# A change to a kernel

A Trainium2 kernel in raw Bass. Each change is traced through the code before it is run; then its result is given, and at the end why.

## The inputs

From the reference program:

~~~python
D_MODEL = 1024
BATCH = 1
SEQ = 256
DEPTH = 2
CHUNK = 64
Q_BLOCK = 128
PLE_DIM = 256
D_FF = 2816
CONV_DIM = 512
CONV_GROUPS = 8
CONV_K = 3
N_HEADS = 8
NOPE_DIM = 128
ROPE_DIM = 64
V_DIM = 128
Q_LORA = 384
KV_LORA = 256
ROPE_THETA = 10000.0
EPS = 1e-6
QK_DIM = NOPE_DIM + ROPE_DIM
ATTN_SCALE = QK_DIM ** -0.5
IN_SPLITS = (CONV_DIM, CONV_DIM, CONV_DIM, Q_LORA, KV_LORA, ROPE_DIM, D_MODEL, D_MODEL)
IN_COLS = sum(IN_SPLITS)
GLA_HEADS = 4
GLA_DK = D_MODEL // 2 // GLA_HEADS
GLA_DV = D_MODEL // GLA_HEADS
GLA_GATE_RANK = 16
GLA_TAU = 16.0
GLA_CHUNK = 64
NSA_HEADS = 16
NSA_GROUPS = 4
NSA_HPG = NSA_HEADS // NSA_GROUPS
NSA_HEAD_DIM = D_MODEL // NSA_HEADS
CMP_BLOCK = 32
CMP_STRIDE = 16
CMP_HIDDEN = 256
SLC_BLOCK = 64
SLC_TOP_N = 16
WINDOW = 512
ROPE_THETA_2 = 500000.0
ROT_DIM = NSA_HEAD_DIM // 4
N_EXPERTS = 16
N_EXPERT_GROUPS = 4
EXPERTS_PER_GROUP = N_EXPERTS // N_EXPERT_GROUPS
TOP_K = 2
D_FF_EXPERT = D_MODEL // 4
DN_ALPHA = (2 * DEPTH) ** 0.25
def setup_inputs(seed=0):
    out = dict(first_inputs(seed))
    for name, value in second_inputs(seed + 1).items():
        if name != "x":
            out[name + "_2"] = value
    return out
def setup_inputs(seed=0):
    import zlib
    import numpy as np
    out = dict(_drawn_inputs(seed))
    spreads = {}
    factors = {'nsa_cmp_pe_2': 2.721}
    for name, (base, spread) in spreads.items():
        noise = np.random.default_rng([zlib.crc32(name.encode()), seed]).standard_normal(out[name].shape)
        drawn = base * np.exp(spread * noise) if base else spread * noise
        out[name] = __import__('jax').numpy.asarray(drawn.astype(out[name].dtype))
    for name, factor in factors.items():
        out[name] = (out[name] * factor).astype(out[name].dtype)
    return out
~~~

## The kernel

This version passes the check below. Parts that the changes do not touch are left out, as marked.

~~~python
import math
from contextlib import ExitStack, contextmanager
import numpy as np
import concourse.bass as bass
from concourse import mybir
F32 = mybir.dt.float32
F32R = mybir.dt.float32r
BF16 = mybir.dt.bfloat16
I32 = mybir.dt.int32
ALU = mybir.AluOpType
ACT = mybir.ActivationFunctionType
AX = mybir.AxisListType
P = 128
T = 256
# ... lines 15 to 20 left out
QL, KVL, ROPE, NOPE, VD, NH = 384, 256, 64, 128, 128, 8
# ... lines 22 to 43 left out
MOE_ORDER = ([(0, 0), (0, 1)] + [(n - (part == 2), part) for n in range(1, TILES) for part in range(3)]
# ... lines 45 to 61 left out
def moe_raws(first):
    ring = [(first + i) % SLOTS for i in range(SLOTS)]
# ... lines 64 to 79 left out
def score_masks():
    p = np.arange(P)
    q = np.concatenate([np.broadcast_to(p[:, None], (P, P)), np.broadcast_to(P + p[:, None], (P, T))], 1)
    k = np.concatenate([np.broadcast_to(p[None], (P, P)), np.broadcast_to(np.arange(T)[None], (P, T))], 1)
    return np.concatenate([np.where(k // CHUNK <= q // CHUNK, 0.0, NEG), np.where(k <= q, 0.0, NEG)],
                          1).astype(np.float32)
def constants():
# ... lines 87 to 123 left out
    put("lower", np.broadcast_to(lower[None], (P, EG, EG)))
    put("earlier", p[:, None] < p[None])
    put("carry", np.broadcast_to(np.tile(np.arange(EG) > 0, TT)[None], (P, TT * EG)))
    put("group", np.broadcast_to(np.arange(EG)[None], (P, EG)))
# ... lines 128 to 145 left out
def weight_stream(a):
    units = []
    for l in range(DEPTH):
# ... lines 149 to 160 left out
        r1 = uq[:, :, NOPE:NOPE + half].reshape(QL, -1)
        r2 = uq[:, :, NOPE + half:].reshape(QL, -1)
        units += [unit(np.concatenate([r1, r2], 1)), unit(nope[:, :512]), unit(nope[:, 512:])]
# ... lines 164 to 195 left out
def small_operands(a):
# ... lines 197 to 217 left out
    put("b_router", np.broadcast_to(a["moe_b_router_2"][None], (P, NE)))
# ... lines 219 to 243 left out
        before = dict(self.count)
# ... lines 245 to 252 left out
def two_blocks(nc, per_trip, stream, consts, masks, smalls, x_in, p_in, pos_in, out):
    n_units = stream.shape[0]
    with ExitStack() as ctx:
# ... lines 256 to 263 left out
        x32 = sb("x32", [P, KD, T])
# ... lines 265 to 287 left out
        raws = [raw[:, s, :] for s in range(SLOTS)] + [x32[:].rearrange("p k t -> p (k t)")]
# ... lines 289 to 312 left out
        def by_block(part, kind):
            flat = part[:].rearrange("p k t -> p (k t)")
# ... lines 315 to 329 left out
        q_rot = view(10252, 4, T)
        k_rot = view(11276, 2, T)
        cos1 = view(13324, T)
        sin1 = view(13580, T)
# ... lines 334 to 338 left out
        merged = x32
        rope_a, rope_b = side, act_gate
# ... lines 341 to 378 left out
        n_tok = x32[:].rearrange("p k t -> p (k t)").rearrange("p (a d) -> p a d", a=TT)
# ... lines 380 to 418 left out
        unit_done = sem("unit_done")
# ... lines 420 to 494 left out
        def _(sp):
            seen = Seen("sp", per_trip)
            n = DEPTH * LAYER_COLS
            for dst, src in ((sml[:, 0:n], smalls[:, 0:n]), (h[:], x_in)):
                sp.dma_start(dst, src).then_inc(stream_in, 16)
# ... lines 500 to 506 left out
            def experts(at):
                order = moe_raws(ring[0] % SLOTS)
                fetched = seen.at(lo_done)
                for u, (n, part) in enumerate(MOE_ORDER):
                    r = order[u]
                    earlier = [v for v in range(u) if order[v] == r]
                    if n == EG and part == 0:
# ... lines 514 to 525 left out
                    if run in (0, EG):
                        source = at + 3 * (EG * min(run, EG - 1) + e) + part
                    else:
                        source = groups[run - 1] * (3 * EG) + (at + 3 * e + part)
# ... lines 530 to 553 left out
        def _(pool):
# ... lines 555 to 564 left out
            for dst, src in ((sml[:, n:], smalls[:, n:]), (masks32, masks), (pos1, pos_in), (p_all, p_in)):
                pool.dma_start(dst, src).then_inc(inputs_in, 16)
# ... lines 567 to 580 left out
            pool.tensor_tensor(x32[:], nsa_q, const("cosk").unsqueeze(1).broadcast_to([P, KD, T]),
                               ALU.mult).then_inc(queries_by_cos, 1)
            for kind in range(2):
                pool.wait_ge(keys_copied, kind + 1)
                pool.tensor_tensor(x32[:, 2 * kind:2 * kind + 2, :], nsa_k32[:, kind],
                                   const("cosk").unsqueeze(1).broadcast_to([P, 2, T]),
# ... lines 587 to 590 left out
            for i in range(KD):
                pool.wait_ge(parts_ready, i + 1)
                parts = nsa_parts[:, i % 2].rearrange("p (x b d) -> p x b d", b=2, d=DH)
                pool.tensor_tensor(nsa_sum[:, i % 2].rearrange("p (x d) -> p x d", d=DH), parts[:, :, 0, :],
                                   parts[:, :, 1, :], ALU.add).then_inc(summed, 1)
            copy_runs(1)
        @block.scalar
        def _(act):
# ... lines 599 to 601 left out
            def step(ins):
                ins.then_inc(act_step, 1)
                act.wait_ge(act_step, seen.more(act_step))
# ... lines 605 to 619 left out
            def split_x(pieces, src, hi, to=0):
                for a, b in pieces:
                    act.wait_ge(x32_ready, seen.more(x32_ready))
                    act.activation(hi[:, to + a:to + b, :], src[:, a:b, :], ACT.Copy).then_inc(xh_ready, 1)
# ... lines 624 to 638 left out
            def squares(src=h, n=KD, to=x32):
                act.activation(to[:, 0:n, :], src[:, 0:n, :], ACT.Square).then_inc(sq_ready, 1)
# ... lines 641 to 680 left out
            def units(n, after=None):
                for j in range(n):
                    split_hi()
                    done = seen.more(unit_done, tag="result")
                    if after is not None:
                        act.wait_ge(unit_done, done)
                        after(j)
            def feed_forward(label, trips, hid_to=y_hi):
                def trip(first):
                    split_hi()
                    if first:
# ... lines 692 to 698 left out
                    if not first:
# ... lines 700 to 781 left out
            with seen.loop(act, "layers", DEPTH) as l:
# ... lines 783 to 790 left out
                squares(kv_c, 2, x32[:, 3:5, :])
                act.wait_ge(for_act, seen.more(for_act))
                act.activation(sin1, trig_x[:, 0, :], ACT.Sin)
                act.activation(cos1, trig_x[:, 1, :], ACT.Sin).then_inc(act_out, 1)
# ... lines 795 to 801 left out
                split_x([(0, 3)], q_c, y_hi, to=4)
# ... lines 803 to 865 left out
            split_x(PIECES, x32, y_hi)
# ... lines 867 to 926 left out
        def _(dve):
# ... lines 928 to 930 left out
            def step(ins):
                ins.then_inc(dve_step, 1)
                dve.wait_ge(dve_step, seen.more(dve_step))
            def mark(signal):
                dve.drain().then_inc(signal, 1)
            def settle():
                dve.drain()
            moe_ring = []
            def split_lo():
                s = ring[0] % SLOTS
                ring[0] += 1
                if moe_ring:
                    r = moe_ring.pop(0)
                    dve.wait_ge(hi_done, seen.more(hi_done, 2))
                    dve.tensor_tensor(w_lo[:, s, :], raws[r], w_hi[:, s, :], ALU.subtract).then_inc(lo_done, 2)
                    return
                for c in UNIT_HALVES:
                    dve.wait_ge(hi_done, seen.more(hi_done))
                    dve.tensor_tensor(w_lo[:, s, c], raw[:, s, c], w_hi[:, s, c], ALU.subtract).then_inc(lo_done, 1)
            def split_x(pieces, src, hi, lo, to=0):
                for a, b in pieces:
                    dve.wait_ge(xh_ready, seen.more(xh_ready))
                    dve.tensor_tensor(lo[:, to + a:to + b, :], src[:, a:b, :], hi[:, to + a:to + b, :],
                                      ALU.subtract).then_inc(x_ready, 1)
            def operand_lo(j, gains, to):
                dve.wait_ge(xh_ready, seen.more(xh_ready))
                hi, lo = to
                for k in (2 * j, 2 * j + 1):
                    ins = dve.scalar_tensor_tensor(lo[:, k, :], h[:, k, :], gains[:, k:k + 1], hi[:, k, :],
                                                   ALU.mult, ALU.subtract)
                ins.then_inc(x_ready, 1)
            def fold_squares():
                dve.wait_ge(sq_ready, seen.more(sq_ready))
                step(dve.tensor_tensor(x32[:, 0:4, :], x32[:, 0:4, :], x32[:, 4:8, :], ALU.add))
                dve.tensor_tensor(x32[:, 0:2, :], x32[:, 0:2, :], x32[:, 2:4, :], ALU.add).then_inc(folded, 1)
            def wait_rstd():
                dve.wait_ge(rstd_ready, seen.more(rstd_ready))
            def times_rstd(dst, src, n=2):
                return dve.tensor_tensor(dst, src, rstd[:].unsqueeze(1).broadcast_to([P, n, T]), ALU.mult)
# ... lines 970 to 972 left out
            def token_norm(i, z, banks, chunks, split=False):
                settle()
# ... lines 975 to 980 left out
                for tt in range(TT):
                    dve.tensor_scalar(normal(tt, 0), z(tt, 0), tok_mv[:, tt, 0:1], tok_rstd[:, tt:tt + 1],
                                      ALU.subtract, ALU.mult).then_inc(first_normal, 1)
                g, b = small("ln_g"), small("ln_b")
                for pair_of in (0, 2):
                    dve.wait_ge(turned, seen.more(turned))
                    seen.more(turned)
                    for k in (2 * pair_of, 2 * pair_of + 1):
                        c = i * KD + k
                        ins = dve.tensor_scalar(h[:, k, :], banks[pair_of][:, (k % 2) * T:(k % 2) * T + T],
                                                g[:, c:c + 1], b[:, c:c + 1], ALU.mult, ALU.add)
                    ins.then_inc(even_normed, 1)
                if split:
                    settle()
                    split_x(PIECES, h, x_hi, x_lo)
            def units(n, after, early=False):
                for j in range(n):
                    late_split = early and j == n - 1
                    if not late_split:
                        split_lo()
                    done = seen.more(unit_done, tag="result")
                    if after is not None:
                        settle()
                        dve.wait_ge(unit_done, done)
                        ins = after(j)
                        if ins is not None:
                            ins.then_inc(evac, 1)
                    if late_split:
                        split_lo()
            def feed_forward(label, trips, hid=(y_hi, y_lo), after=None):
                def trip(first):
                    split_lo()
                    settle()
                    if first:
# ... lines 1015 to 1022 left out
                    if not first:
# ... lines 1024 to 1026 left out
                    dve.tensor_tensor(hid[1][:, 0:2, :], side[:], hid[0][:, 0:2, :],
                                      ALU.subtract).then_inc(hid_ready, 1)
# ... lines 1029 to 1032 left out
                settle()
                for b in range(4):
# ... lines 1035 to 1040 left out
                    dve.scalar_tensor_tensor(hb, db, 0.5, hb, ALU.mult, ALU.add).then_inc(norm_in, 1)
# ... lines 1042 to 1044 left out
            def copy_to(dst, width=2):
                return lambda j: dve.tensor_copy(dst[:, 2 * j:2 * j + width, :], pair(j % 4)[:, 0:width, :])
            def attention(items, scale, probs):
                for t in range(items + 5):
                    if 0 <= t - 5:
                        i = t - 5
                        dve.wait_ge(xh_ready, seen.more(xh_ready))
                        dve.tensor_tensor(y_lo[:, i, :], psd[:, 2 + i % 2, 0:T], y_hi[:, i, :],
                                          ALU.subtract).then_inc(o_done, 1)
# ... lines 1054 to 1074 left out
            settle()
# ... lines 1076 to 1078 left out
            split_lo()
            fold_squares()
            with seen.loop(dve, "layers", DEPTH) as l:
                settle()
                dve.tensor_copy(cur[:], sml[:, bass.ds(l * LAYER_COLS, LAYER_COLS)])
                dve.tensor_copy(gain_in[:], sml[:, bass.ds(l * LAYER_COLS + LAYER_COLS, KD)])
                feed_forward("ffn1", FF_TRIPS, after=(gain("mix"), (x_hi, x_lo)))
                fold_squares()
                low_rank = [(q_c[:, 0:2, :], 2), (q_c[:, 2:3, :], 1), (kv_c, 2), (k_r[:, 0:1, :], 1)]
                first, second = slice(0, P // 2), slice(P // 2, P)
                def low(j):
                    if j == 0:
                        wait_rstd()
                        dve.wait_ge(pool_ready, 1)
                    dst, n = low_rank[j]
                    if j == 3:
                        for to, part in ((second, first), (first, second)):
                            dve.tensor_tensor(k_r[to, 1, :], pair(j)[part, 0, :], rstd[part], ALU.mult)
                    return times_rstd(dst, pair(j)[:, 0:n, :], n)
                units(4, low)
                mark(low_in)
                angle = rope_a[:, 0, :]
                step(dve.tensor_copy(angle, pos1))
                step(dve.tensor_scalar(angle, angle, const("inv_freq"), None, ALU.mult))
                magic = 1.5 * 2.0 ** 23
                for i, turn in enumerate((0.0, 0.25)):
                    ins = dve.tensor_scalar(trig_n[:, i, :], angle, 1.0 / (2.0 * PI), turn, ALU.mult, ALU.add)
                step(ins)
                step(dve.tensor_scalar(trig_n, trig_n, magic, None, ALU.add))
                step(dve.tensor_scalar(trig_n, trig_n, -magic, None, ALU.add))
                src = angle.unsqueeze(1).broadcast_to([P, 2, T])
                for part in TURN_PARTS:
                    step(dve.scalar_tensor_tensor(trig_x, trig_n, -part, src, ALU.mult, ALU.add))
                    src = trig_x
                step(dve.tensor_scalar(trig_x[:, 1, :], trig_x[:, 1, :], 0.5 * PI, None, ALU.add))
                dve.tensor_scalar(trig_x, trig_x, 3.1415925, -3.1415925, ALU.min, ALU.max).then_inc(for_act, 1)
                dve.memset(conv_z[:, :, 0:2], 0.0)
                units(2, lambda j: times_rstd(conv_c[:, 2 * j:2 * j + 2, :], pair(j)))
                seen.more(sq_ready, 2)
                settle()
                wait_rstd()
                for src, gains, i, n in ((q_c, gain("qn"), 0, 3), (kv_c, gain("kvn"), 1, 2)):
                    for k in range(n):
                        ins = dve.scalar_tensor_tensor(src[:, k, :], src[:, k, :], gains[:, k:k + 1],
                                                       rstd_low[:, i, :], ALU.mult, ALU.mult)
                    ins.then_inc(x32_ready, 1)
                def times_c(j):
                    c, z = conv_c[:, 2 * j:2 * j + 2, :], conv_z[:, 2 * j:2 * j + 2, 2:T + 2]
                    step(dve.tensor_tensor(z, pair(2 + j), c, ALU.mult))
                    return times_rstd(z, z)
                units(2, times_c)
                settle()
                taps = gain("conv")
                for tap in range(3):
                    for k in range(4):
                        w = taps[:, 3 * k + tap:3 * k + tap + 1]
                        z = conv_z[:, k, tap:tap + T]
                        if tap == 0:
                            ins = dve.tensor_scalar(conv_c[:, k, :], z, w, None, ALU.mult)
                        else:
                            ins = dve.scalar_tensor_tensor(conv_c[:, k, :], z, w, conv_c[:, k, :],
                                                           ALU.mult, ALU.add)
                    step(ins)
                def times_b(j):
                    c = conv_c[:, 2 * j:2 * j + 2, :]
                    step(dve.tensor_tensor(c, pair(j), c, ALU.mult))
                    return times_rstd(c, c)
                units(2, times_b)
                split_x([(0, 3)], q_c, y_hi, y_lo, to=4)
                split_x([(0, 2)], kv_c, y_hi, y_lo)
                units(4, lambda j: times_rstd(g_conv[:, 2 * j:2 * j + 2, :], pair((2 + j) % 4)))
                mark(for_act)
                dve.wait_ge(act_out, seen.more(act_out))
                dve.tensor_tensor(rope_a[:, 0, :], k_r[:, 0, :], cos1, ALU.mult)
                step(dve.tensor_tensor(rope_a[:, 1, :], k_r[:, 1, :], sin1, ALU.mult))
                for j, combined in enumerate((ALU.subtract, ALU.subtract, ALU.add, ALU.add)):
                    r = slice(32 * j, 32 * j + 32)
                    ins = dve.tensor_tensor(k_rot[r, j % 2, :], rope_a[r, 0, :], rope_a[r, 1, :], combined)
                step(ins)
                units(4, lambda j: times_rstd(g_mla[:, 2 * j:2 * j + 2, :], pair((2 + j) % 4)))
# ... lines 1159 to 1181 stand in the diff
                attention(NH, SCALE, probs1)
                units(1, lambda j: dve.tensor_tensor(merged[:, 4:8, :], four(1), g_conv[:, 4:8, :], ALU.mult))
                def merge(j):
                    m = merged[:, 2 * j:2 * j + 2, :]
                    step(dve.tensor_tensor(side[:], pair(j), g_mla[:, 2 * j:2 * j + 2, :], ALU.mult))
                    dve.tensor_tensor(m, m, side[:], ALU.add).then_inc(x32_ready, 1)
                    if j > 0:
                        split_x([PIECES[j - 1]], merged, x_hi, x_lo)
                units(4, merge, early=True)
                split_x([PIECES[3]], merged, x_hi, x_lo)
                def residual(j):
                    hj = h[:, 2 * j:2 * j + 2, :]
                    dve.tensor_tensor(hj, hj, pair(j), ALU.add).then_inc(norm_in, 1)
                    if j > 0:
                        operand_lo(j - 1, gain("ffn2"), (y_hi, y_lo))
                units(4, residual, early=True)
                operand_lo(3, gain("ffn2"), (y_hi, y_lo))
                fold_squares()
                dve.wait_ge(act_out, seen.more(act_out))
                dve.tensor_tensor(x_lo[:, 6:8, :], p_all[:, bass.ds(l * 2, 2), :], x_hi[:, 6:8, :],
                                  ALU.subtract).then_inc(x_ready, 1)
                feed_forward("ffn2", FF_TRIPS, (x_hi, x_lo), after=(gain("ple"), (y_hi, y_lo)))
                units(2, None)
                fold_squares()
                seen.more(gate_out, 2)
                def add_embedding(j):
                    hj, gj, pj = (t[:, 2 * j:2 * j + 2, :] for t in (h, g_conv, g_mla))
                    dve.wait_ge(gate_out, seen.more(gate_out))
                    step(dve.tensor_tensor(gj, gj, pj, ALU.mult))
                    dve.tensor_tensor(hj, hj, gj, ALU.add).then_inc(norm_in, 1)
                split_lo()
                settle()
                wait_rstd()
                for j in range(4):
                    dve.wait_ge(unit_done, seen.more(unit_done, tag="result"))
                    times_rstd(g_conv[:, 2 * j:2 * j + 2, :], pair(j)).then_inc(for_act, 1)
                    if j > 0:
                        add_embedding(j - 1)
                    if j > 1:
                        operand_lo(j - 2, gain_in, (x_hi, x_lo))
                    if j < 3:
                        split_lo()
                add_embedding(3)
                operand_lo(2, gain_in, (x_hi, x_lo))
                operand_lo(3, gain_in, (x_hi, x_lo))
                fold_squares()
            split_lo()
            settle()
            wait_rstd()
            dve.wait_ge(unit_done, seen.more(unit_done, tag="result"))
            times_rstd(gla_q[:, 0:2, :], pair(0)).then_inc(evac, 1)
            g = small("final")
            for k in range(KD):
                ins = dve.scalar_tensor_tensor(h[:, k, :], h[:, k, :], g[:, k:k + 1], rstd[:], ALU.mult, ALU.mult)
            ins.then_inc(h_scaled, 1)
            dve.memset(gla_carry, 1.0)
            units(1, lambda j: times_rstd(gla_q[:, 2:4, :], pair(1)))
            step(dve.memset(gla_carry.rearrange("p h (n c) -> p (h n) c", c=CHUNK)[:, :, 0:1], 0.0))
            dve.wait_ge(pe_out, seen.more(pe_out))
            dve.tensor_copy(gla_low[0:GRANK, :], psd[0:GRANK, 0, 0:T]).then_inc(for_pe, 1)
            units(1, lambda j: times_rstd(gla_k[:, 0:2, :], pair(2)))
            dve.wait_ge(pe_out, seen.more(pe_out))
            for tt in range(TT):
                dve.tensor_copy(rms_by_token[:, tt:tt + 1], psd[:, 3, tt * P:tt * P + 1])
            for i in range(GH):
                dve.tensor_scalar(gla_z[:, i, :], psd[:, 1 + i // 2, (i % 2) * T:(i % 2) * T + T],
                                  small("b_gate")[:, i:i + 1], None, ALU.add)
            mark(for_act)
            units(1, lambda j: times_rstd(gla_k[:, 2:4, :], pair(3)), early=True)
            dve.wait_ge(act_out, seen.more(act_out))
            step(dve.scalar_tensor_tensor(gla_z, gla_z, 0.0, gla_t, ALU.min, ALU.subtract))
            flat = "p h t -> p (h t)"
            step(dve.tensor_tensor_scan(gla_b.rearrange(flat), gla_carry.rearrange(flat),
                                        gla_z.rearrange(flat), 0.0, ALU.mult, ALU.add))
            by_chunk = "p h (n c) -> p (h n) c"
            b_c = gla_b.rearrange(by_chunk, c=CHUNK)
            n_c = GH * T // CHUNK
            dve.tensor_tensor(gla_t.rearrange(by_chunk, c=CHUNK),
                              b_c[:, :, CHUNK - 1:CHUNK].broadcast_to([P, n_c, CHUNK]), b_c,
                              ALU.subtract).then_inc(for_act, 1)
# ... lines 1262 to 1277 left out
            settle()
# ... lines 1279 to 1286 left out
            keep = const("same_chunk").bitcast(I32).unsqueeze(1).broadcast_to([P, 4, P])
# ... lines 1288 to 1291 left out
            def gate_scaled_to(j):
                dst = gla_r[:, 2 * j:2 * j + 2, :]
                times_rstd(dst, pair(j)).then_inc(r_scaled, 1)
            for i in range(GH):
# ... lines 1296 to 1301 left out
                for n in (1, 2):
                    decay = gla_eb[:, i, (n + 1) * CHUNK - 1:(n + 1) * CHUNK]
                    ins = dve.scalar_tensor_tensor(gla_state[:, i, n, :], gla_state[:, i, n - 1, :], decay,
                                                   kv[n], ALU.mult, ALU.add)
# ... lines 1306 to 1310 left out
            for i in range(GH):
                dve.wait_ge(head_squared, i + 1)
                dve.tensor_tensor(x32[:, 2 * i:2 * i + 2, :], pair(i), gla_r[:, 2 * i:2 * i + 2, :],
                                  ALU.mult).then_inc(heads_read, 1)
            settle()
            wait_rstd()
            for i, piece in enumerate(PIECES):
                for k in range(*piece):
                    ins = dve.scalar_tensor_tensor(x32[:, k, :], x32[:, k, :], small("gla_g")[:, k % 2:k % 2 + 1],
                                                   gla_rs[:, i, :], ALU.mult, ALU.mult)
                ins.then_inc(x32_ready, 1)
                if i > 0:
                    split_x([PIECES[i - 1]], x32, y_hi, y_lo)
            split_x([PIECES[3]], x32, y_hi, y_lo)
# ... lines 1325 to 1330 left out
            def beats(score, n_x, rank):
                def at(t, mine):
                    v = t[:, 0:n_x * EG].rearrange("p (x e) -> p x e", e=EG)
                    v = v.unsqueeze(3) if mine else v.unsqueeze(2)
                    return v.broadcast_to([P, n_x, EG, EG])
# ... lines 1336 to 1339 left out
                lower = const("lower").bitcast(I32).unsqueeze(1).broadcast_to([P, n_x, EG * EG])
                gt3, ge3 = (t[:, full].rearrange("p (x m) -> p x m", m=EG * EG) for t in (r_gt, r_ge))
                step(dve.copy_predicated(gt3, lower, ge3))
                step(dve.tensor_reduce(rank, r_gt[:, full].rearrange("p (x i) -> p x i", i=EG), AX.X, ALU.add))
            def moe(last):
                by_token = "p (a e) -> p a e"
                x_e = "p (x e) -> p x e"
                def tokens_lo(half):
                    c = slice(512 * half, 512 * half + 512)
                    for tt in range(TT):
                        dve.wait_ge(token_hi, seen.more(token_hi))
                        ins = dve.tensor_tensor(token_l[:, tt, c], token_banks[2 * half + tt],
                                                token_h[:, tt, c].bitcast(F32), ALU.subtract)
                    return ins
                def slots(j):
                    dve.wait_ge(slots_hi, seen.more(slots_hi))
                    ks = slice(2 * j, 2 * j + 2)
                    dve.tensor_tensor(slots_of[1][:, :, ks, :], psd_of(j).rearrange("p (k b s) -> p b k s", k=2, s=P),
                                      slots_of[0][:, :, ks, :].bitcast(F32), ALU.subtract).then_inc(slots_lo, 1)
# ... lines 1359 to 1363 left out
                def hidden_lo(n):
                    dve.wait_ge(moe_hid_hi, seen.more(moe_hid_hi))
                    dve.tensor_tensor(hid_l[:, n % 2], psa[:, 2 + n % 2, 0:SIDE].rearrange("p (k s) -> p k s", k=2),
                                      hid_h[:, n % 2].bitcast(F32), ALU.subtract).then_inc(moe_hid_lo, 1)
                def out_lo(b):
                    for half in range(2):
                        c = slice(512 * half, 512 * half + 512)
                        dve.wait_ge(moe_out_hi, seen.more(moe_out_hi))
                        dve.tensor_tensor(y_l[:, b, c], psd[:, 2 * b + half, :], y_h[:, b, c].bitcast(F32),
                                          ALU.subtract).then_inc(moe_out_lo, 1)
                moe_ring.extend(moe_raws(ring[0] % SLOTS)[3:])
                dve.wait_ge(scores_ready, seen.more(scores_ready))
                bias = small("b_router").unsqueeze(1).broadcast_to([P, TT, NE])
                step(dve.tensor_tensor(r_b.rearrange(by_token, a=TT), r_s.rearrange(by_token, a=TT), bias, ALU.add))
                beats(r_b, TT * NE // EG, r_rank)
                step(dve.scalar_tensor_tensor(r_tmp, r_rank, 2.0, r_b, ALU.is_lt, ALU.mult))
                step(dve.tensor_reduce(r_grp, r_tmp.rearrange(x_e, e=EG), AX.X, ALU.add))
# ... lines 1381 to 1383 left out
                dve.tensor_tensor_scan(r_upto, const("carry"), r_win, 0.0, ALU.mult, ALU.add).then_inc(counted, 1)
# ... lines 1385 to 1388 left out
                step(dve.tensor_reduce(r_at, r_slot.rearrange(by_token, a=TT), AX.X, ALU.add))
# ... lines 1390 to 1397 left out
                step(dve.tensor_tensor(r_which, const("group")[:, 1:EG], r_second, ALU.subtract))
# ... lines 1399 to 1402 left out
                step(dve.tensor_tensor(r_sel.rearrange(x_e, e=EG), r_sel.rearrange(x_e, e=EG),
                                       r_win.unsqueeze(2).broadcast_to([P, TT * EG, EG]), ALU.mult))
                step(dve.tensor_tensor(r_sel, r_sel, r_s, ALU.mult))
                step(dve.tensor_reduce(r_den, r_sel.rearrange(by_token, a=TT), AX.X, ALU.add))
                step(dve.reciprocal(r_den, r_den))
                dve.tensor_tensor(r_tmp.rearrange(by_token, a=TT), r_sel.rearrange(by_token, a=TT),
                                  r_den.unsqueeze(2).broadcast_to([P, TT, NE]), ALU.mult).then_inc(gates_ready, 1)
# ... lines 1410 to 1412 left out
                dve.copy_predicated(slot_gates[:, 1:EG, :], r_second.bitcast(I32).unsqueeze(2).broadcast_to(
# ... lines 1414 to 1435 left out
            def shifted(kind):
                dst = nsa_c32[:, kind].rearrange("p (q s) t -> p q s t", s=2)
                src = pair(kind)
                low, high = slice(0, DH), slice(DH, P)
                dve.tensor_copy(dst[low, :, 0, :], src[low])
                dve.tensor_copy(dst[high, :, 0, 0:T - 1], src[low, :, 1:T])
                dve.tensor_copy(dst[low, :, 1, :], src[high])
                return dve.tensor_copy(dst[high, :, 1, 0:T - 1], src[high, :, 1:T])
# ... lines 1444 to 1446 left out
            def block_low(a):
                dve.wait_ge(xh_ready, seen.more(xh_ready))
                for i0 in (0, 8):
                    lo, hi = (by_block(part, a)[:, i0:i0 + 8, 0:60].rearrange("p i (c g) -> p i c g", g=NG)
                              for part in (y_lo, y_hi))
                    dve.tensor_tensor(lo, block_tokens(a, i0), hi, ALU.subtract)
                dve.tensor_tensor(by_block(y_lo, a)[:, :, 60:62], pe_both, by_block(y_hi, a)[:, :, 60:62],
                                  ALU.subtract).then_inc(x_ready, 1)
# ... lines 1455 to 1468 left out
            step(dve.tensor_tensor(nsa_q, psd[:].rearrange("p a (b t) -> p (a b) t", b=2),
                                   const("sink").unsqueeze(1).broadcast_to([P, KD, T]), ALU.mult))
            step(dve.tensor_tensor(nsa_q, nsa_q, x32[:], ALU.add))
# ... lines 1472 to 1480 left out
            dve.tensor_tensor(seen_gate.rearrange(by_head, a=TT), g_c[:, :, :, 0],
                              const("any_key").unsqueeze(2).broadcast_to([P, TT, NHEADS]), ALU.mult)
# ... lines 1483 to 1488 left out
            dve.tensor_tensor(nsa_hid, hid[:, :, 0:60], stats[:, 32:36].unsqueeze(2).broadcast_to([P, 4, 60]),
                              ALU.add).then_inc(for_act, 1)
            dve.wait_ge(act_out, seen.more(act_out))
            dve.wait_ge(pads_zeroed, 1)
            for k in range(2):
                src = nsa_hid[:, 2 + k, :].rearrange("p (c g) -> p g c", g=NG).unsqueeze(2)
                ins = dve.tensor_copy(nsa_hidr[:, k].rearrange("p g (r c) -> p g r c", r=4)[:, :, :, 0:NCMP],
                                      src.broadcast_to([P, NG, 4, NCMP]))
# ... lines 1497 to 1504 left out
            for half in range(2):
                r = slice(half * DH, (half + 1) * DH)
                three = "p (c q s) -> p s q c"
                dve.tensor_tensor(nsa_kc[r, :, half, 0:NCMP], nsa_kcm[r, 0:60].rearrange(three, q=2, s=2)[:, half],
                                  nsa_kct[r, 0:60].rearrange(three, q=2, s=2)[:, half], ALU.add)
# ... lines 1510 to 1515 left out
            def rope_keys(kind, dst, products):
                keys, tmp = nsa_k32[:, kind], x32[:, 2 * kind:2 * kind + 2, :]
                dve.wait_ge(keys_by_cos, kind + 1)
                step(dve.tensor_tensor(keys, products, const("sink").unsqueeze(1).broadcast_to([P, 2, T]), ALU.mult))
                for half in range(2):
                    r = slice(half * DH, (half + 1) * DH)
                    dve.tensor_tensor(dst[r, :, half, :], keys[r], tmp[r], ALU.add)
            dve.wait_ge(pe_out, seen.more(pe_out, 3))
            cm = const("cmask").rearrange("p (a c) -> p a c", a=TT)[:, :, 0:16].unsqueeze(2)
            step(dve.tensor_tensor(nsa_s, psd[:, 0, :].rearrange("p (a h c) -> p a h c", a=TT, c=16),
                                   cm.broadcast_to([P, TT, NHEADS, 16]), ALU.add))
# ... lines 1527 to 1530 left out
            dve.tensor_tensor(rows_s, rows_s, top.unsqueeze(2).broadcast_to([P, nrow, 16]),
                              ALU.subtract).then_inc(for_act, 1)
            rope_keys(0, nsa_ks, pair(3))
            dve.wait_ge(act_out, seen.more(act_out))
            step(dve.tensor_reduce(total, rows_p, AX.X, ALU.add))
            step(dve.reciprocal(share, total))
            step(dve.tensor_tensor(share, share, seen_gate, ALU.mult))
            dve.tensor_tensor(nsa_rows.rearrange("p a h c -> p (a h) c")[:, :, 0:16], rows_p,
                              share.unsqueeze(2).broadcast_to([P, nrow, 16]), ALU.mult).then_inc(for_pe, 1)
# ... lines 1540 to 1547 left out
            for t in range(items + 8):
                if t >= 11 and (t - 11) % 4 == 0:
                    i = (t - 11) // 4
                    dve.wait_ge(xh_ready, seen.more(xh_ready))
                    dve.tensor_tensor(y_lo[:, i, :], psa[:, 3, 0:T], y_hi[:, i, :], ALU.subtract).then_inc(o_done, 1)
# ... lines 1553 to 1569 left out
                if t >= 7 and (t - 7) % 4 == 0 and t - 7 < items:
                    i = (t - 7) // 4
                    settle()
                    dve.wait_ge(pv_done, seen.more(pv_done))
                    dve.tensor_tensor(nsa_parts[:, i % 2].rearrange("p (x d) -> p x d", d=DH),
                                      psd[:, 2 + i % 2, :].rearrange("p (x d) -> p x d", d=DH),
                                      nsa_share[:, i % 2].unsqueeze(2).broadcast_to([P, 8, DH]),
# ... lines 1577 to 1584 left out
        def _(pe):
# ... lines 1586 to 1594 left out
            def settle(leave=0):
                while len(pending) > leave:
                    signal = pending.pop(0)
                    pe.wait_ge(signal, seen.more(signal))
            def product(out, w, x, first, last, weights_move=False):
                (wh, wl), (xh, xl) = w, x
                for n, (a, b) in enumerate(((wh, xh), (wh, xl), (wl, xh))):
                    lhs, rhs = (b, a) if weights_move else (a, b)
                    ins = pe.matmul(out, lhs, rhs, start=first and n == 0, stop=last and n == 2,
# ... lines 1604 to 1607 left out
            def columns(outs, nk, x, k0=0, first_wait=(), ready=x_ready):
                s = take()
                n = len(outs)
                for j, out in enumerate(outs):
# ... lines 1612 to 1621 left out
            def dense(n, nk, blocks, operand, signal=evac, first_wait=(), k0=0, bank=0,
                      acc=psa, ready=x_ready):
                banks = max(1, blocks // 2)
                for j in range(n):
                    settle(4 // banks - 1)
# ... lines 1627 to 1641 left out
            def residual(out, tt, ks, first=False):
                for n, k in enumerate(ks):
                    pe.matmul(out[:, n * P:n * P + P], h[:, k, tt * P:tt * P + P], const("alpha_ident"),
                              start=first and n == 0, stop=False, skip_group_check=True)
            def projected_residual(bank):
                for tt in range(TT):
                    residual(psa[:, bank, tt * T:tt * T + T], tt, (2 * bank, 2 * bank + 1), first=tt == 0)
# ... lines 1649 to 1661 left out
            def token_norm(banks):
                keep_warm(12, banks[3])
                for half, ready in enumerate((first_normal, second_normal)):
# ... lines 1665 to 1671 left out
            def feed_forward(label, trips, operand=x, hid=y):
# ... lines 1673 to 1690 left out
                stat(psa[:, 3, 0:T], x32, 2, wait=folded)
# ... lines 1692 to 1702 left out
            def moe():
                tri, w = const("earlier"), small("w_router").rearrange("p (k e) -> p k e", k=KD)
                for j, piece in enumerate(PIECES):
# ... lines 1706 to 1725 left out
                for tt in range(TT):
                    upto = r_upto[:, tt * EG:tt * EG + EG - 1].unsqueeze(1).broadcast_to([P, TT + 1, EG - 1])
# ... lines 1728 to 1742 left out
                def gate_up(n, part):
                    s, b = take(), n // EG
                    for j in range(4):
                        k = 4 * part + j
# ... lines 1747 to 1754 left out
                def down(n):
# ... lines 1756 to 1758 left out
                    for half in range(2):
                        if run in (0, EG):
                            out = psd[:, 2 * (run // EG) + half, :]
                        else:
                            out = psd[:, bass.ds(second[run - 1] * 2 + half, 1), :]
# ... lines 1764 to 1798 left out
                for n in range(1, TILES):
# ... lines 1800 to 1802 left out
                    if n == 1:
                        pe.wait_ge(one_hot_copied, seen.more(one_hot_copied))
                        pe.wait_ge(group_known, seen.more(group_known))
                        second = [pe.value_load(second_block[0:1, run:run + 1], min_val=0, max_val=1)
# ... lines 1807 to 1826 left out
            def attention(items, mask, scores, lhs_v, probs, probs_t, meanwhile):
                def score(t):
                    out = psa[:, (t + 2) % 4, 0:384]
                    diagonal(out, mask)
                    for tt in range(TT):
                        keys = P * (tt + 1)
                        terms = scores(t, tt, keys)
                        for n, (a, b) in enumerate(terms):
# ... lines 1835 to 1851 left out
                for t in range(items + 3):
                    if t < items:
                        score(t)
                    if t == 2:
                        settle()
# ... lines 1857 to 1866 left out
            with seen.loop(pe, "layers", DEPTH):
                feed_forward("ffn1", FF_TRIPS)
                for j, n in enumerate((2, 1, 2, 1)):
                    dense(1, KD, n, x, first_wait=STARTS if j == 0 else (), bank=j)
                    if j == 0:
                        stat(psd[:, 3, 0:T], x32, 2, wait=folded)
                dense(2, KD, 2, x)
                seen.more(sq_ready)
                stat(psd[:, 0, 0:T], x32, 3, signal=None, wait=sq_ready)
                stat(psd[:, 0, T:2 * T], x32[:, 3:5, :], 2, wait=sq_ready)
# ... lines 1877 to 1879 left out
                settle(1)
# ... lines 1881 to 1883 left out
                settle(2)
                columns([block_of(b, psd) for b in range(KD)], 2, y)
                pending.append(act_evac)
                settle(1)
# ... lines 1888 to 1899 left out
                settle(1)
                rest = []
                def convolved(part):
                    if part == 0:
                        rest.append(take())
                    for j in ((0, 1), (2,), (3,))[part]:
# ... lines 1906 to 1909 left out
                    if part == 2:
                        ins.then_inc(unit_done, 1)
                        pending.append(evac)
                def mla_scores(t, tt, keys):
                    q = slice(tt * P, tt * P + P)
                    return [(q_n[:, t, q], keys_n[:, t, 0:keys]),
                            (q_rot[:, t // 2, q], k_rot[:, t % 2, 0:keys])]
# ... lines 1917 to 1919 left out
                settle()
# ... lines 1921 to 1927 left out
                settle(1)
                for j in range(4):
                    if j == 2:
                        settle()
                    dense(1, KD, 2, y, signal=None, first_wait=STARTS if j == 0 else (), bank=j)
                    if j == 0:
                        stat(psd[:, 3, 0:T], x32, 2, wait=folded)
# ... lines 1935 to 1938 left out
            stat(psa[:, 3, 0:T], x32, 2, wait=folded)
# ... lines 1940 to 1955 left out
            settle()
# ... lines 1957 to 1980 left out
            settle()
# ... lines 1982 to 1996 left out
            settle()
# ... lines 1998 to 2030 left out
            settle(3)
# ... lines 2032 to 2045 left out
            settle(2)
# ... lines 2047 to 2051 left out
            settle()
# ... lines 2053 to 2058 left out
            settle(1)
# ... lines 2060 to 2079 left out
            settle()
# ... lines 2081 to 2106 left out
            settle()
# ... lines 2108 to 2169 left out
def kernel(**inputs):
# ... lines 2171 to 2175 left out
    arrays = {
# ... lines 2177 to 2182 left out
        "pos_in": np.ascontiguousarray(np.broadcast_to(a["positions"][0][None], (P, T))),
# ... lines 2184 to 2197 left out
~~~

## The check

Each version is built for the chip and then run in the instruction-level simulator with its race detector on. The run must end, and the outputs must be finite and agree with the reference within bounds. A version can fail by a data race, a semaphore race, a deadlock, NaN or inf, wrong values, a read of memory that it has not written, or a refusal by the build. The simulator fills memory that was never written with NaN and refuses most reads of bytes that still belong to an earlier tile.

## Change 1, to the kernel above

~~~diff
--- before.py
+++ after.py
@@ -1159,23 +1159,20 @@
                 mark(x32_ready)
                 mark(for_act)
                 split_x([(0, 4)], conv_c, x_hi, x_lo)
+                turned_q = q_rot.rearrange("p (i e) t -> p i e t", e=2)
+                r1_cos, r2_sin, r2_cos, r1_sin = (x32[:, 2 * i:2 * i + 2, :] for i in range(4))
                 def query(j):
-                    c = cos1.unsqueeze(1).broadcast_to([P, 2, T])
-                    s = sin1.unsqueeze(1).broadcast_to([P, 2, T])
                     r1, r2 = four(0, psd)[:, 0:2, :], four(0, psd)[:, 2:4, :]
-                    dve.tensor_tensor(rope_a[:], r1, c, ALU.mult)
-                    step(dve.tensor_tensor(rope_b[:], r2, s, ALU.mult))
-                    turned_q = q_rot.rearrange("p (i e) t -> p i e t", e=2)
-                    def combine(to, combined):
-                        for e, part in enumerate((first, second)):
-                            ins = dve.tensor_tensor(turned_q[to, :, e, :], rope_a[part], rope_b[part], combined)
-                        return ins
-                    step(combine(first, ALU.subtract))
-                    dve.tensor_tensor(rope_a[:], r2, c, ALU.mult)
-                    step(dve.tensor_tensor(rope_b[:], r1, s, ALU.mult))
-                    return combine(second, ALU.add)
+                    for dst, r, table in ((r1_cos, r1, cos1), (r2_sin, r2, sin1), (r2_cos, r2, cos1),
+                                          (r1_sin, r1, sin1)):
+                        ins = dve.tensor_tensor(dst, r, table.unsqueeze(1).broadcast_to([P, 2, T]), ALU.mult)
+                    return ins
                 units(1, query)
-                units(3, None)
+                units(1, None)
+                for to, a, b, combined in ((first, r1_cos, r2_sin, ALU.subtract), (second, r2_cos, r1_sin, ALU.add)):
+                    for e, part in enumerate((first, second)):
+                        dve.tensor_tensor(turned_q[to, :, e, :], a[part], b[part], combined)
+                units(2, None)
                 units(1, lambda j: dve.tensor_copy(vals, psa[:].rearrange("p (a b) t -> p a (b t)", a=2)))
                 dve.wait_ge(act_out, seen.more(act_out, 2))
                 units(1, lambda j: dve.tensor_tensor(merged[:, 0:4, :], four(0, psd), g_conv[:, 0:4, :], ALU.mult))
~~~

### Trace

1. The diff, in order.
   - `turned_q` moves out of `query`. It is a view of `q_rot` [P, 4, T], seen as [P, 2, 2, T].
   - `r1_cos, r2_sin, r2_cos, r1_sin` are new names for `x32[:, 0:2]`, `[:, 2:4]`, `[:, 4:6]` and `[:, 6:8]`.
   - `query` loses its writes to `rope_a`/`rope_b`, its three `step` calls and both `combine` calls. Four multiplies from psd banks 0 and 1 remain, and the last is returned for `evac`.
   - `units(3, None)` becomes `units(1, None)`, four combining instructions into `turned_q`, then `units(2, None)`.

2. Counts. Formerly one unit with `query` was followed by three with None. Now it is one, then 1 + 2 = 3. Each unit takes one `split_lo` (two `hi_done` waits and two `lo_done` increments outside the MoE ring) and one `seen.more(unit_done, tag="result")`. `query` still returns one instruction, so `evac` rises by 1 as before. The removed steps took their `dve_step` increments and waits away in pairs. PE's `settle` waits see the same `evac` total, so no deadlock follows.

3. Shapes and operand rules. `r1` and `r2` are two 256-column blocks each from `four(0, psd)`. Each multiply reads one PSUM tensor and one SBUF table and writes fp32 to SBUF. Two PSUM tensor inputs never meet in one instruction. In a combine, `a[part]` and `b[part]` both start at partition 0 or both at 64, so the two SBUF inputs share a quadrant, as the Trainium skill on VectorE asks. With `to=first`, e=0 and e=1 write partitions 0 to 63; with `to=second`, 64 to 127. All of `q_rot` is covered. Legal.

4. Algebra. The first half is r1·cos − r2·sin; the second is r2·cos + r1·sin. The old code formed the same four products and combined them to the same destinations. The loop names `a`, `b`, `part` and `ins` replace nothing read later in the printed lines. The values agree if the reads see completed writes.

5. Is `x32` free when `query` writes it? Its earlier contents are squares: `squares(kv_c, 2, x32[:, 3:5, :])` on ACT and the three blocks read by `stat(psd[:, 0, 0:T], x32, 3, ...)`. DVE passed `wait_rstd()` before it used `rstd_low[:, i, :]`, and those statistics come from PE's reads of the squares. ACT's `split_x([(0, 3)], q_c, y_hi, to=4)` reads `q_c`, not `x32`. The next printed write is `merged[:, 0:4, :]` (`merged = x32`) in a DVE unit whose `units` call issues a drain first. ACT's lines around this place are partly left out. The printed ones show no clash.

6. Does PE get PSUM back too early? The fourth multiply is the last reader of psd banks 0 and 1 and carries `evac`. The passing step pattern lets one completion cover the preceding DVE instruction, for example a plain multiply followed by `step(...)`. The combines do not touch PSUM, so releasing the banks before them is sound.

7. Does PE read `q_rot` before the combines finish? The old `evac` of this unit covered `combine(second, ...)`; the new one does not. `mla_scores` reads `q_rot[:, t // 2, q]`, and `attention` scores t=0 and t=1 before its printed `if t == 2: settle()`. The last `evac`, that of the `merged[:, 0:4, :]` unit, may therefore still be pending there. However, PE must take the units after the combines. The low parts of the `vals` unit come from `split_lo` instructions queued after the combines on DVE's strict FIFO, carrying `lo_done`. PE's wait for the `vals` weights thus follows the combines. This closes on `.then_inc(lo_done, 1)` with the order of the hunk, although `take()`'s body is left out.

8. The DVE queue between the products and the combines, number u being the query unit:
   - `split_lo` for u+2, `settle()`, `wait_ge(unit_done, done)`;
   - x32[0:2] = r1·cos; x32[2:4] = r2·sin; x32[4:6] = r2·cos; x32[6:8] = r1·sin, then `evac` +1;
   - `units(1, None)`: `split_lo` for u+3 is `wait_ge(hi_done, ...)`, a subtract, `wait_ge(hi_done, ...)`, a subtract;
   - combine 1: reads `x32[0:64, 0:2]` and `x32[0:64, 2:4]`.

   Does `units(1, None)` drain? Its body reads `if after is not None: settle(); dve.wait_ge(unit_done, done)`. With `after` None both are skipped; `seen.more` only advances a Python-side count. So no drain and no wait on `evac` or `dve_step` lies between the products and their readers.

9. Could `hi_done` order it indirectly? ACT raises `hi_done` for u+3 after splitting that weight unit. This would order the products only if ACT had first waited for something that follows their completion. The printed ACT `units` does `split_hi()` and then, with an `after`, waits on `unit_done`. Unit u's `unit_done` comes from PE before DVE evacuates u, since the DVE products themselves wait on it. It therefore cannot prove that they completed. PE's waits on `evac` reach ACT only through later products. `split_hi`'s body is left out, but no printed edge leads from `evac` back to this wait.

10. Do the two intervening subtracts suffice? The Trainium skill on VectorE says that the pipeline flush is not a data-visibility fence, and that same-engine read-after-write needs a semaphore. It also reports that one intervening DVE op removed the stale read on silicon. The check is about recorded ordering, though. `lo_done` on the two subtracts is never waited for by DVE before the combines, so nothing establishes that the products completed. The kernel itself treats this as an obligation: `units` calls `settle()` after `split_lo` and before any `after`, though two subtracts stand there too, and the old `query` had `step(...)` on the second product before combining.

11. Trace of all four combines. Combines 1 and 2 read x32[0:4]; combines 3 and 4 read x32[4:8]. Nothing orders any of them after the products, and the last product is only two subtracts away. The combines write disjoint parts of `q_rot` and need no order among themselves. The following `units(2, None)` does not drain either, and the first drain is in the `vals` unit, after the reads. The hazard appears on every layer trip regardless of timing, because the missing edge is structural.

12. Weighing. Counts, shapes, PSUM release, `x32` lifetime and PE's read of `q_rot` close on printed lines. The open fault is a DVE read-after-write on `x32` with neither drain nor completion wait, left by the removed `step` and by `units(1, None)` skipping `settle()`. Values might well come out right, so the race detector should be what objects, reporting a data race on `x32`. The remaining doubt is whether an unseen edge through ACT, or the detector's view of intervening instructions, covers it.

Verdict before the run: it fails with a data race (chance of passing: 19 in 100).

### Result

The version failed with a data race.

~~~text
RaceCondition: Single-core race (core 0)
READ(x32) without proper synchronization with prior op WRITE(x32) which is DVE instruction #244, but this READ is only synchronized with DVE instructions through #243.
Prior Instruction I-3522 : DVE TensorTensor wait:S[unit_done]>=R[DVE_tmp_3519] out=[dt.float32@x32_set:[[2048, 128], [1, 512]]] in=[dt.float32@psd_set:[[2048, 128], [1, 512]], dt.float32@arena_49_set+13324:[[16384, 128], [0, 2], [1, 256]]] op=AluOpType.mult 
[cut]
~~~

## Trying a fix

Step 8 found it. The prior WRITE(x32), DVE #244 (I-3522), is the `r1_cos` product: its inputs are `psd_set` and `cos1` at 13324, and it waits on `unit_done`. The reader lies past the cut, likely combine 1. `settle()` before the combines supplies completion of all four products.

~~~diff
--- before.py
+++ after.py
@@ -1170,4 +1170,5 @@
                 units(1, query)
                 units(1, None)
+                settle()
                 for to, a, b, combined in ((first, r1_cos, r2_sin, ALU.subtract), (second, r2_cos, r1_sin, ALU.add)):
                     for e, part in enumerate((first, second)):
~~~

The drain stands after all four products and before their first reader, as `settle()` does between `units(2, times_c)` and the taps that read `conv_z`. It changes no semaphore count and waits for no other engine, so it brings no deadlock. What remains is a hidden second race: a left-out line that uses `x32` or the bytes of `q_rot` around the later combines. The printed lines show none, which makes a pass likely. Chance of passing: 88 in 100.

The patched version passed the check.

The run confirms that `settle()` there gives the check the order it lacked; the patched version was not run on a chip. For the check it cures the fault and keeps the whole change. The drain also waits for the two subtracts of `units(1, None)`, which the combines do not read. A `settle()` right before `units(1, None)` would stand between the products and the combines without waiting for those subtracts; no run tested it.

## Why change 1 failed

The rule, from the message and from the Trainium skill on VectorE, is that on VectorE queue order does not make a same-engine write visible. The old `query` met it with `step(...)` on the second product of each pair.

On the chip (not run) harm is unlikely: the same page measured that one intervening DVE op removes the stale read, and at least four instructions stand between each product and its first reader.

On a chip. Only the checker objects to this; by the code and the pages no harm to the result on a chip follows (not run).

The trace in hindsight. Step 8 decided it, and it holds.

Step 7 is incomplete in "scores t=0 and t=1 before its printed `if t == 2: settle()`". `score(t)` stands above that test, so t=0, 1 and 2 are scored first.

Step 11 is misleading in "the last product is only two subtracts away". That is the distance to combine 1. The last product's first reader is combine 3, with two subtracts and two combines between, four instructions.

Steps 5, 7 and 9 leaned on left-out ACT lines, `take()` and `split_hi`. The message settles step 9's doubt, since no hidden edge ordered the read. The patched version passes with the same `x32` reuse and `q_rot` reads, so the simulator found no second fault there.

To carry over. When a DVE read is moved out of a callback into the gap after a helper such as `units(1, None)`, check whether the helper, with those arguments, really drains or waits for something that follows the write's completion. Instructions between the write and the read give no recorded order by themselves.
